# A change to a kernel

A Trainium2 kernel in Tile. Each change is traced through the code before it is run; then its result is given, and at the end why.

## The inputs

From the reference program:

~~~python
D_MODEL = 1024
BATCH = 1
SEQ = 512
DEPTH = 2
DEC_BATCH = 8
DEC_SEQ = 8
PAST_LEN = 4096
PAGE_SIZE = 128
N_A_LAYERS = DEPTH // 2
N_B_LAYERS = DEPTH - N_A_LAYERS
D_RNN = D_MODEL
N_RNN_BLOCKS = 8
RNN_BLOCK = D_RNN // N_RNN_BLOCKS
CONV_WIDTH = 4
RG_C = 8.0
HEAD_DIM = 64
N_HEADS = D_MODEL // HEAD_DIM
N_KV_HEADS = 4
GROUP = N_HEADS // N_KV_HEADS
WINDOW = 128
ROT_DIM = HEAD_DIM // 4
ROPE_THETA = 500000.0
D_FF = ((8 * D_MODEL + 3 * 256 - 1) // (3 * 256)) * 256
EPS = 1e-6
NEG_INF = -1e30
kernel_name = 'yoco_rglru_swa_sink_adaln_step'
_drawn_inputs = setup_inputs
def setup_inputs(seed: int = 0) -> dict:
    key = jax.random.key(seed)
    ks = iter(jax.random.split(key, 32))
    f32 = jnp.float32
    D = D_MODEL
    def nrm(shape, scale):
        return jax.random.normal(next(ks), shape, f32) * scale
    u = jax.random.uniform(next(ks), (N_A_LAYERS, D_RNN), f32, 0.9, 0.999)
    a0 = u ** (1.0 / RG_C)
    rnn_lambda = jnp.log(a0) - jnp.log1p(-a0)
    return {
        'x_prompt': nrm((BATCH, SEQ, D), 1.0),
        'x_sample': nrm((DEC_BATCH, DEC_SEQ, D), 1.0),
        'c_prompt': nrm((BATCH, D), 1.0),
        'c_sample': nrm((DEC_BATCH, D), 1.0),
        'state_conv': nrm((N_A_LAYERS, DEC_BATCH, CONV_WIDTH - 1, D_RNN), 1.0),
        'state_h': nrm((N_A_LAYERS, DEC_BATCH, D_RNN), 0.5),
        'cache_k': nrm((DEC_BATCH, WINDOW, N_KV_HEADS, HEAD_DIM), 1.0),
        'cache_v': nrm((DEC_BATCH, WINDOW, N_KV_HEADS, HEAD_DIM), 1.0),
        'ada_w': nrm((DEPTH, D, 6 * D), 0.5 * D ** -0.5),
        'ada_b': nrm((DEPTH, 6 * D), 0.05),
        'norm_g': 1.0 + nrm((DEPTH, 2, D), 0.02),
        'rnn_w_in': nrm((N_A_LAYERS, D, 2 * D_RNN), D ** -0.5),
        'rnn_conv_w': nrm((N_A_LAYERS, CONV_WIDTH, D_RNN), CONV_WIDTH ** -0.5),
        'rnn_conv_b': nrm((N_A_LAYERS, D_RNN), 0.02),
        'rnn_gate_w': nrm((N_A_LAYERS, N_RNN_BLOCKS, RNN_BLOCK, 2 * RNN_BLOCK), RNN_BLOCK ** -0.5),
        'rnn_gate_b': nrm((N_A_LAYERS, N_RNN_BLOCKS, 2 * RNN_BLOCK), 0.1),
        'rnn_lambda': rnn_lambda,
        'rnn_w_out': nrm((N_A_LAYERS, D_RNN, D), D_RNN ** -0.5),
        'kv_ada_w': nrm((D, 2 * D), 0.5 * D ** -0.5),
        'kv_ada_b': nrm((2 * D,), 0.05),
        'kv_norm_g': 1.0 + nrm((D,), 0.02),
        'w_kv': nrm((D, 2 * N_KV_HEADS * HEAD_DIM), D ** -0.5),
        'attn_w_q': nrm((N_B_LAYERS, D, N_HEADS * HEAD_DIM), D ** -0.5),
        'attn_sinks': nrm((N_B_LAYERS, N_HEADS), 1.0),
        'attn_w_o': nrm((N_B_LAYERS, N_HEADS * HEAD_DIM, D), (N_HEADS * HEAD_DIM) ** -0.5),
        'ffn_w_in': nrm((DEPTH, D, 2 * D_FF), D ** -0.5),
        'ffn_w_out': nrm((DEPTH, D_FF, D), D_FF ** -0.5),
        'final_g': 1.0 + nrm((D,), 0.02),
    }
def setup_inputs(seed=0):
    import zlib
    import numpy as np
    out = dict(_drawn_inputs(seed))
    spreads = {}
    factors = {'norm_g': 2.831, 'kv_norm_g': 8.84, 'attn_sinks': 8.0, 'final_g': 9.779}
    for name, (base, spread) in spreads.items():
        noise = np.random.default_rng([zlib.crc32(name.encode()), seed]).standard_normal(out[name].shape)
        drawn = base * np.exp(spread * noise) if base else spread * noise
        out[name] = __import__('jax').numpy.asarray(drawn.astype(out[name].dtype))
    for name, factor in factors.items():
        out[name] = (out[name] * factor).astype(out[name].dtype)
    return out
~~~

## The kernel

This version passes the check below. Parts that the changes do not touch are left out, as marked.

~~~python
import math
from collections import deque
from contextlib import ExitStack
import numpy as np
import concourse.bass as bass
import concourse.tile as tile
from concourse import mybir
from concourse.masks import make_identity
from concourse._compat import with_exitstack
F32 = mybir.dt.float32
F32R = mybir.dt.float32r
BF16 = mybir.dt.bfloat16
AF = mybir.ActivationFunctionType
ALU = mybir.AluOpType
AX = mybir.AxisListType
P = 128
D = 1024
KC = D // P
DFF = 2816
NF = DFF // P
NB = 8
NT = 8
HP = 256
HC = 288
CW = 300
XW = 303
EPS = 1e-6
# ... lines 28 to 33 stand in the diff
KVSH, KVSC = 6, 7
L1 = 8
TABLES = [("exp", {"Exp", "Tanh"}), ("sigmoid", {"Sigmoid", "Tanh"}), ("sqrt", {"Sqrt"}),
          ("gelu", {"Gelu_apprx_tanh", "Tanh"}), ("silu", {"Silu", "Tanh"})]
FREE_FUNCS = {"Identity", "Copy", "Square"}
def _free(ap):
    n = 1
    for _, c in ap.ap[1:]:
# ... lines 42 to 67 left out
        for name, args, kw in self.chain:
# ... lines 69 to 72 left out
class Recorder:
    def __init__(self, shadow):
        self.shadow = shadow
        self.ops = []
# ... lines 77 to 79 left out
        self.order = {}
        self.bias = 0
# ... lines 82 to 93 left out
        hi = o
        for st, c in ap.ap[1:]:
            hi += abs(st) * (c - 1)
        return ap.tensor.name, p0, p0 + ap.ap[0][1], o * size, (hi + 1) * size
    def add(self, eng, emit, cost, outs, ins, func=None, lat=0):
        op = Op()
        op.i = len(self.ops)
        op.prio = op.i + self.bias
        op.eng, op.emit, op.cost, op.func, op.lat = eng, emit, cost, func, lat
        op.preds, op.succ, op.allocs, op.tiles = set(), [], [], set()
        for ap, wr in [(x, False) for x in ins] + [(x, True) for x in outs]:
            if str(ap.space).endswith(bass.MemoryType.DRAM):
                continue
            n, p0, p1, lo, hi = self.region(ap)
            if _is_psum(ap):
                p0, p1, lo, hi = 0, P, 0, 2048
            op.tiles.add(n)
            h = self.hist.setdefault(n, [])
            if n in self.kind_of and n not in op.allocs:
                op.allocs.append(n)
            keep = []
            for e in h:
                q, ewr, a0, a1, b0, b1 = e
                if (wr or ewr) and q is not op and a0 < p1 and p0 < a1 and b0 < hi and lo < b1:
                    op.preds.add(q)
                    if wr and p0 <= a0 and a1 <= p1 and lo <= b0 and b1 <= hi:
                        continue
                keep.append(e)
            keep.append((op, wr, p0, p1, lo, hi))
            self.hist[n] = keep
        self.ops.append(op)
        return op
    def schedule(self):
        import bisect
        last = {}
# ... lines 129 to 153 left out
        def alloc_time(op, now):
            t = 0.0
            for n in op.allocs:
# ... lines 157 to 159 left out
                sl = slots[k]
# ... lines 161 to 165 left out
                if o[nxt[k]] != n:
                    if len(sl) <= self.kinds[k][1]:
                        return None
                    u = sorted(sl)[self.kinds[k][1]]
                else:
                    u = min(sl)
                t = max(t, u)
            return t
        def lat(p, op):
            if p.eng == op.eng:
# ... lines 176 to 201 stand in the diff
            if best is None:
                raise RuntimeError("no instruction can go: " + str({e: [(o.i, o.allocs) for _, _, o in avail[e][:3]] for e in engs}) + str({k: len(v) for k, v in slots.items()}))
            _, s, op, sw = best
# ... lines 205 to 211 stand in the diff
                    continue
                k = self.kind_of[n]
                c = [u for u in slots[k] if u <= s] or slots[k]
                slots[k].remove(max(c) if c is not slots[k] else min(c))
                got.add(n)
            op.start = s
            if op.lat:
                free[e] = s + op.cost
# ... lines 220 to 224 left out
            for n in op.tiles:
                if n in last:
                    last[n] -= 1
                    rel_at[n] = max(rel_at[n], op.end)
                    if last[n] == 0:
                        slots[self.kind_of[n]].append(rel_at[n] + 100)
            for q in op.succ:
                q.npred -= 1
                q.ready = max(q.ready, op.end + lat(op, q))
# ... lines 234 to 239 stand in the diff
SAME = {"PE": 0.0, "DVE": 60.0, "ACT": 60.0, "POOL": 60.0, "SP": 0.0}
CROSS = {"PE": 200.0, "DVE": 150.0, "ACT": 150.0, "POOL": 150.0, "SP": 0.0}
class Engine:
    def __init__(self, rec, eng, obj):
        self.rec, self.eng, self.obj = rec, eng, obj
    def __getattr__(self, name):
        def call(*args, **kw):
            self.record(name, args, kw)
        return call
    def record(self, name, args, kw):
        eng, obj = self.eng, self.obj
        outs, ins, vals = [], [], list(args) + list(kw.values())
        isap = lambda v: hasattr(v, "ap") and hasattr(v, "tensor")
        first = kw["out"] if "out" in kw else args[0]
        outs.append(first)
        if isap(kw.get("accum_out")):
            outs.append(kw["accum_out"])
        ins = [v for v in vals if isap(v) and not any(v is o for o in outs)]
        f = max([_free(x) for x in outs + ins])
        scal = len([x for x in ins if _free(x) == 1 and len(x.ap) <= 2 and f > 1])
        ps_ = any(_is_psum(x) for x in ins)
        func, lat = None, 0
        if name == "matmul":
            if kw.get("start") is not True:
# ... lines 264 to 270 stand in the diff
            src = args[1]
            n = max(_free(first) * first.ap[0][1], _free(src) * src.ap[0][1])
            cost, lat = (460.0 if eng == "SP" else 1020.0), n * 4 / 360.0 + 5
        elif eng == "ACT":
            cost = (52 if ps_ else 94) + 0.8333 * f + (0, 90, 187)[min(scal, 2)]
            func = str(args[2]).split(".")[-1] if name == "activation" else "Copy"
        elif eng == "DVE":
            if name == "reciprocal":
                cost = 62 + 6.28 * f
            elif name == "memset":
                cost = 20 + 0.5 * f
            else:
# ... lines 283 to 289 stand in the diff
                cost = 260 + 3.33 * f if scal else 95 + 1.05 * f
            else:
                cost = 120 + 3.3 * min(f, 32) + max(f - 32, 0) * 1.1
        self.rec.add(eng, lambda: getattr(obj, name)(*map(real, args), **{k: real(v) for k, v in kw.items()}), cost, outs, ins, func, lat)
class Slots:
    def __init__(self, rec, pool, kind, w, bufs, dt=F32, reserve=2):
        self.rec, self.pool, self.kind, self.w, self.bufs, self.dt, self.reserve = rec, pool, kind, w, bufs, dt, reserve
# ... lines 297 to 306 left out
    def done(self):
        self.kind.live -= 1
@with_exitstack
def trunk_kernel(ctx, tc, a):
    nc = tc.nc
    rec = Recorder(a["shadow"])
    V, S, G, T, Q = (Engine(rec, n, o) for n, o in (("DVE", nc.vector), ("ACT", nc.scalar), ("POOL", nc.gpsimd), ("PE", nc.tensor), ("SP", nc.sync)))
    cp = ctx.enter_context(tc.tile_pool(name="cp", bufs=1))
    pmm = ctx.enter_context(tc.tile_pool(name="pmm", bufs=7, space=bass.MemoryType.PSUM))
    pada = ctx.enter_context(tc.tile_pool(name="pada", bufs=1, space=bass.MemoryType.PSUM))
    def const(shape, name, dt=F32):
        return cp.tile(shape, dt, tag=name, name=name)
    cnt = [0]
    def ps(pool=pmm, tag="mm"):
        cnt[0] += 1
        return rec.tile(pool, tag, 7 if tag == "mm" else 1, 3 if tag == "mm" else 0, [P, 512], F32, f"{tag}{cnt[0]}")
    def aux():
        return ps()
    x = [const([P, KC, HC], f"x{h}") for h in range(2)]
    hkind = [Slots(rec, cp, f"h{h}", KC * 2 * HC, 1) for h in range(2)]
    raws = Slots(rec, cp, "raw", D, NRAW)
    whs = Slots(rec, cp, "wh", D, 2 * NHI, F32R)
    regs = Slots(rec, cp, "reg", 5120, 1)
    sl = Slots(rec, cp, "sl", SLOT, NSL)
    ta = Slots(rec, cp, "ta", SLOT, NTA)
    tb = Slots(rec, cp, "tb", SLOT, NTB)
# ... lines 333 to 342 stand in the diff
    shT = const([P, NB, KC], "shT")
    xtail = const([P, KC, 3], "xtail")
    cvo = const([P, 2, 4, 3, KC], "cvo")
# ... lines 346 to 359 stand in the diff
    c9 = raws()
    cst = [c9.f[0:9, 0:512], c9.f[0:9, 512:1024]]
    for q in range(2):
        Q.dma_start(cst[q][0:1, :], a["c_prompt"][:, q * 512 : q * 512 + 512])
        Q.dma_start(cst[q][1:9, :], a["c_sample"][:, q * 512 : q * 512 + 512])
    vb = [sl() for _ in range(6)]
# ... lines 366 to 379 left out
    adar = regs()
    xt = [adar.f[:, t * D : (t + 1) * D] for t in range(5)]
    for t in (0, 1, 4, 2, 3):
        if t < 4:
            Q.dma_start(xt[t], a["x_prompt"][0, t * P : (t + 1) * P, :])
        else:
            Q.dma_start(xt[t][0:64, :], a["x_sample"].rearrange("b t d -> (b t) d"))
    for q in range(2):
        S.activation(cst[q], cst[q], AF.Silu)
# ... lines 389 to 405 stand in the diff
    cbT = vecT[:, 72:80]
    gbT = vecT[:, 80:96].rearrange("p (n t) -> p n t", t=2)
    lamT = vecT[:, 96:104]
    for t in (0, 1, 4, 2, 3):
        if t < 4:
            for q in range(2):
                pt = aux()
# ... lines 413 to 415 left out
                dst = x[t // 2][:, 4 * q : 4 * q + 4, (t % 2) * P : (t % 2) * P + P]
                src = pt.rearrange("p (k n) -> p k n", k=4)
# ... lines 418 to 421 left out
        else:
            pt = aux()
            for c in range(KC):
                T.transpose(pt[:, c * 64 : (c + 1) * 64], xt[t][0:64, c * P : (c + 1) * P], ident[0:64, 0:64])
            src = pt.rearrange("p (c n) -> p c n", c=KC)
            for h in range(2):
                V.tensor_copy(x[h][:, :, HP:HC], src[:, :, 32 * h : 32 * h + 32])
    def vectors():
        pt = aux()
        T.transpose(pt[:, 0:96], v1[0:96, :], ident[0:96, 0:96])
        T.transpose(pt[:, 128:160], v6[0:32, :], ident[0:32, 0:32])
        V.tensor_copy(abT[:, 0:96], pt[:, 0:96])
        V.tensor_copy(vecT[:, 0:32], pt[:, 128:160])
    def vectors_rest():
        pt = aux()
# ... lines 437 to 439 left out
        pt = aux()
# ... lines 441 to 450 left out
    def decay_rates():
        tw = sl()
        z, neg, msk, scl, p_, w_, w2, s_ = [tw.f[:, 8 * i : 8 * i + 8] for i in range(8)]
        V.tensor_scalar(hgb[:], vecT[:, 80:96], 0.5, None, ALU.mult)
        V.tensor_scalar(neg, lamT, -1.0, None, ALU.mult)
        V.tensor_tensor(z, lamT, neg, ALU.max)
        V.tensor_scalar(z, z, 87.0, None, ALU.min)
        V.memset(scl, 1.0)
        for kk in (64, 32, 16, 8, 4, 2, 1):
            V.tensor_scalar(msk, z, kk * math.log(2.0), None, ALU.is_ge)
            V.scalar_tensor_tensor(z, msk, -kk * math.log(2.0), z, ALU.mult, ALU.add)
            V.tensor_scalar(w_, msk, -1.0, 1.0, ALU.mult, ALU.add)
            V.scalar_tensor_tensor(w_, msk, 2.0 ** -kk, w_, ALU.mult, ALU.add)
            V.tensor_tensor(scl, scl, w_, ALU.mult)
            yield
        V.memset(p_, 1.0)
        for n in range(11, 0, -1):
            V.scalar_tensor_tensor(p_, p_, -1.0 / n, z, ALU.mult, ALU.mult)
            V.tensor_scalar(p_, p_, 1.0, None, ALU.add)
            if n % 2 == 0:
                yield
        V.tensor_tensor(p_, p_, scl, ALU.mult)
        V.tensor_scalar(w_, p_, 2.0, None, ALU.add)
        V.reciprocal(w_, w_)
        V.tensor_tensor(w_, w_, p_, ALU.mult)
        V.tensor_tensor(w2, w_, w_, ALU.mult)
        yield
        V.memset(s_, 1.0 / 17)
        for n in range(15, 0, -2):
            V.tensor_tensor(s_, s_, w2, ALU.mult)
            V.tensor_scalar(s_, s_, 1.0 / n, None, ALU.add)
            if n % 4 == 1:
                yield
        V.scalar_tensor_tensor(s_, s_, 2.0, w_, ALU.mult, ALU.mult)
        V.scalar_tensor_tensor(s_, neg, 0.0, s_, ALU.max, ALU.add)
# ... lines 486 to 569 stand in the diff
        return mods[:, g, c, 1 + 4 * h : 5 + 4 * h].unsqueeze(2).to_broadcast([P, 4, NT])
    def v48(t):
        return t.rearrange("p (b t) -> p b t", b=4)
    def square(h, c):
        if c == 0:
            S.activation(acc[h][:], x[h][:, c, :], AF.Square)
        else:
            s = ta()
# ... lines 578 to 626 stand in the diff
    class Unit:
        def __init__(self, kc, srcs):
            self.kc, self.srcs, self.raw, self.hi, self.lo = kc, srcs, None, None, None
            self.left = 2
    units = []
# ... lines 632 to 645 left out
        u.hi, u.lo = whs(), whs()
# ... lines 647 to 658 left out
    def unit_cols(w, c0, k0=0, kc=KC):
        src = w[k0 * P : (k0 + kc) * P, c0 : c0 + P].rearrange("(k p) n -> p k n", p=P)
        u = Unit(kc, [(ALL, slice(0, kc), ALL, src)])
        units.append(u)
        return u
    def product(o, u, ops, first=True, last=True):
        n = u.kc
        hi, lo = u.hi.r, u.lo.r
        for k in range(n):
            xh, xl = ops[k]
            ks = slice(k * P, (k + 1) * P)
# ... lines 670 to 672 left out
    class Job:
        def __init__(self, cost, run, need=(), drops=(), after=None):
            self.cost, self.run, self.need, self.drops, self.after = cost, run, need, drops, after
    jobs = []
    def linear(u, ops, evac, after=None):
        def run(h):
            o = ps()
            product(o[:, 0:HC], u, ops(h))
            evac(h, o)
        jobs.append(Job(0.369 * u.kc, run, (u,), (u,), after))
    def residual(h, o, c, g, last):
        xp, xs = x[h][:, c, 0:HP], v48(x[h][:, c, HP:HC])
        V.scalar_tensor_tensor(xp, o[:, 0:HP], mp(g, c), xp, ALU.mult, ALU.add)
        t = ta()
        V.tensor_tensor(v48(t.f[:, 0:32]), v48(o[:, HP:HC]), msam(g, c, h), ALU.mult)
        G.tensor_tensor(xs, xs, v48(t.f[:, 0:32]), ALU.add)
        t.done()
        if last:
            square(h, c)
    RN = [[None] * KC, [None] * KC]
# ... lines 693 to 701 stand in the diff
                G.tensor_copy(b[:, 0:3], xtail[:, c, :])
            S.copy(b[:, 3 : 3 + HP], o[:, 0:HP])
            sam = b[:, 259:303].rearrange("p (b t) -> p b t", t=11)
            S.copy(sam[:, :, 3:11], v48(o[:, HP:HC]))
            G.tensor_copy(sam[:, :, 0:3], scv[:, h, :, :, c])
            if h == 0:
                G.tensor_copy(xtail[:, c, :], b[:, 256:259])
            else:
                G.tensor_copy(pco[:, :, c], b[:, 256:259])
            G.tensor_copy(cvo[:, h, :, :, c], sam[:, :, 8:11])
            y = s1.f[:, 0:CW]
# ... lines 713 to 774 stand in the diff
                G.tensor_copy(hA[:, c : c + 1], s0.f[:, 255:256])
            else:
                G.tensor_copy(ho[:, 64 + c : 65 + c], s0.f[:, 255:256])
            G.tensor_copy(
# ... lines 779 to 786 stand in the diff
        T.transpose(t[0:96, 0:P], cvo[:, 0].rearrange("p b w c -> p (b w c)"), ident[:])
        T.transpose(t[0:96, P : 2 * P], cvo[:, 1].rearrange("p b w c -> p (b w c)"), ident[:])
        T.transpose(t[0:24, 2 * P : 3 * P], pco.rearrange("p w c -> p (w c)"), ident[:])
        T.transpose(t[0:72, 3 * P : 4 * P], ho[:], ident[:])
        V.tensor_copy(s.f[0:96, 0:256], t[0:96, 0:256])
        V.tensor_copy(s.f[0:24, 256:384], t[0:24, 256:384])
        V.tensor_copy(s.f[0:72, 384:512], t[0:72, 384:512])
        for h in range(2):
            G.dma_start(a["sample_conv"][0, 4 * h : 4 * h + 4].rearrange("b w (r p) -> (b w r) p", p=P), s.f[0:96, h * P : (h + 1) * P])
        G.dma_start(a["prompt_conv"][0, 0].rearrange("w (r p) -> (w r) p", p=P), s.f[0:24, 256:384])
# ... lines 797 to 807 stand in the diff
            V.tensor_tensor(v[:, 0:HP], v[:, 0:HP], s0.f[:, 0:HP], ALU.mult)
            V.tensor_tensor(v48(v[:, HP:HC]), v48(v[:, HP:HC]),
                            s0.f[:, 259:303].rearrange("p (b t) -> p b t", t=11)[:, :, 0:8], ALU.mult)
            RN[h][c] = sl(F32R), sl(F32R)
            split(RN[h][c][0].r[:, 0:HC], RN[h][c][1].r[:, 0:HC], v)
# ... lines 813 to 820 stand in the diff
            modulated_h(h, gsc, gsh)
        return f
    def rnn_done(h):
# ... lines 824 to 829 stand in the diff
            unit_cols(a["rnn_w_out"][0], m * P),
            lambda h: [(s0.r[:, 0:HC], s1.r[:, 0:HC]) for s0, s1 in RN[h]],
            lambda h, o, m=m: residual(h, o, m, G1, True),
            rnn_done if m == KC - 1 else None,
        )
    def ffn(l, g, after):
# ... lines 836 to 841 left out
        def evac_up(f):
            def run(h, o):
# ... lines 844 to 854 left out
        def outs(f0, n, last):
            def ops(h):
# ... lines 857 to 1019 left out
    def new_stat():
        nstat[0] += 1
        return stat[nstat[0] % 4]
# ... lines 1023 to 1086 left out
    OS = [None, None]
# ... lines 1088 to 1092 left out
    def attn_sample(bl):
        def run(h):
# ... lines 1095 to 1124 left out
            def second():
# ... lines 1126 to 1139 left out
                for j in range(2):
                    r = slice(64 * j, 64 * j + 64)
                    dst = OS[h].f[r, 0:256].rearrange("p (g l b t) -> p g l b t", g=2, l=4, b=4)[:, :, :, bl, :]
                    src = av[r, 0:P].rearrange("p (g j l t) -> p g j l t", g=2, j=2, l=4)[:, :, j]
# ... lines 1144 to 1148 left out
    def attn_fin(h):
        flush(0)
        src = OS[h].f[:, 0:256].rearrange("p (c n) -> p c n", c=KC)
# ... lines 1152 to 1155 left out
        def __init__(self, cost, fa, fb, after=None):
# ... lines 1157 to 1172 left out
        linear(u, hops, lambda h, o, m=m: residual(h, o, m, L1 + G1, True), norm_h(L1 + SC2, L1 + SH2) if m == KC - 1 else None)
    Y = [None, None]
    yt = [None, None]
    def final_chunk(h, c):
# ... lines 1177 to 1180 left out
        t = aux()
        for b in range(2):
            T.transpose(t[:, b * P : (b + 1) * P], x[h][:, c, b * P : (b + 1) * P], ident[:])
        T.transpose(t[0:32, 2 * P : 3 * P], x[h][:, c, HP:HC], ident[:])
        cs = slice(c * P, (c + 1) * P)
        S.copy(yt[h][0][:, cs], t[:, 0:P])
        V.tensor_copy(yt[h][1][:, cs], t[:, P : 2 * P])
# ... lines 1188 to 1237 stand in the diff
    n = len(jobs)
    while ib < n:
        if ia < n and ca - cb_ < LAG:
            j = jobs[ia]
            miss = [u for u in j.need if u.hi is None]
            if len(miss) + nhi[0] <= NHI:
                for _ in miss:
# ... lines 1245 to 1250 left out
                ca += j.cost
                ia += 1
                load_more()
                if nconv[0] < len(units) and nhi[0] < NHI and nload[0] > nconv[0]:
                    nxt = units[nconv[0]]
                    if ia < n and nxt in jobs[ia].need:
                        convert()
# ... lines 1258 to 1266 stand in the diff
        j.run(1)
        if j.after:
            j.after(1)
        for u in j.drops:
            drop(u)
        cb_ += j.cost
# ... lines 1273 to 1315 left out
def kernel(**inputs):
# ... lines 1317 to 1320 left out
    data = {name: np.ascontiguousarray(inputs[name]) for name in _INS}
# ... lines 1322 to 1330 left out
    aps["shadow"] = [other.tile_pool(name="shadow", bufs=1).__enter__(),
                     other.tile_pool(name="shadowp", bufs=1, space=bass.MemoryType.PSUM).__enter__()]
# ... lines 1333 to 1336 left out
~~~

## The check

Each version is built for the chip and then run in the instruction-level simulator with its race detector on. The run must end, and the outputs must be finite and agree with the reference within bounds. A version can fail by a data race, a semaphore race, a deadlock, NaN or inf, wrong values, a read of memory that it has not written, or a refusal by the build. The simulator fills memory that was never written with NaN and refuses most reads of bytes that still belong to an earlier tile. Tile gives a tile its slot at its first write; tiles of one tag take their slots in the order in which the code first writes them, while other ready work may be reordered; a deadlock over slots is found when the kernel is built. The race detector takes semaphore waits and drains, with what follows from them, as order. Queue order serves between TensorE's matmuls and transposes, except in the row-tile case below; on another engine it does not order a compute instruction's write after an earlier compute instruction's read, whatever the distance. It also counts as data races, when nothing orders them, two engines on one PSUM bank and 32-partition quadrant, reads included; two matmuls from different row tiles of one tiling mode into one bank and quadrant; and two Pool instructions in which different Q7 cores both read or both write the same 16 partitions, the cores being counted from each operand's start partition. A wait on an engine's compute instruction covers its earlier compute instructions. Most reads of SBUF or PSUM bytes last written under another tensor's name are refused, padding included.

## Change 1, to the kernel above

~~~diff
--- before.py
+++ after.py
@@ -28,6 +28,12 @@
 SLOT = 304
 LAG = 9.5
 NHI = 5
+ADA = 0.56
+SWW = 2500.0
+BETA = 1.0
+SPW = 100
+RNN = "x0 x1 x2 g0 g1 x3 y0 y1 x4 g2 g3 x5 y2 y3 x6 g4 g5 x7 y4 y5 g6 g7 y6 y7"
+LOOK = {"PE": 24, "DVE": 24, "ACT": 24, "POOL": 24, "SP": 24}
 NRAW = 3
 NSL, NTA, NTB, NTD = 37, 5, 5, 5
 SH1, SC1, G1, SH2, SC2, G2 = range(6)
@@ -176,26 +182,35 @@
                 return SAME[p.eng]
             return CROSS[p.eng]
         n_left = len(self.ops)
+        sp = deque(o.i for o in self.ops if o.eng == "SP")
+        done = set()
         while n_left:
             best = None
+            while sp and sp[0] in done:
+                sp.popleft()
+            sp_next = sp[0] if sp else 0
             for e in engs:
                 f = free[e]
                 pick = None
                 seen = 0
                 for pr, i, op in avail[e]:
+                    if e == "SP" and i > sp_next + SPW:
+                        break
                     at = alloc_time(op, f) if op.allocs else 0.0
                     if at is None:
                         seen += 1
-                        if seen > 24:
+                        if seen > LOOK[e]:
                             break
                         continue
                     s = max(f, op.ready, at)
                     sw = e == "ACT" and op.func and op.func not in FREE_FUNCS and (table[0] is None or op.func not in TABLES[table[0]][1])
-                    key = (max(s, f + 1e-9), 1 if sw else 0, pr) if s > f else (f, 1 if sw else 0, pr)
+                    if sw:
+                        s = max(s, f + 1283)
+                    key = (s + (SWW if sw else 0) + BETA * pr, pr)
                     if pick is None or key < pick[0]:
                         pick = (key, s, op, sw)
                     seen += 1
-                    if seen > 24:
+                    if seen > LOOK[e]:
                         break
                 if pick and (best is None or pick[1] < best[1]):
                     best = pick
@@ -205,7 +220,6 @@
             e = op.eng
             avail[e].remove((op.prio, op.i, op))
             if sw:
-                s += 1283
                 table[0] = next(j for j, (_, fs) in enumerate(TABLES) if op.func in fs)
             for n in op.allocs:
                 if n in got:
@@ -234,6 +248,7 @@
                 if q.npred == 0:
                     push(q)
             out.append(op)
+            done.add(op.i)
             n_left -= 1
         out.sort(key=lambda o: (o.start, o.i))
         return out
@@ -264,7 +279,9 @@
                 ins.append(first)
             n = _free(first)
             dt = args[2].dtype
-            cost = max(n, 256) / 2.4 + 3 if dt == F32R else (25 if dt == BF16 else max(213.0, n * 4 / 2.4))
+            cost = max(n, 256) / 2.4 + 3 if dt == F32R else max(213.0, n * 4 / 2.4)
+            if first.ap[0][1] == 32 and args[1].ap[0][1] == P and n >= P:
+                cost = n / 2.4 + 30
         elif name == "transpose":
             cost = 107.0
         elif name == "dma_start":
@@ -283,7 +300,7 @@
                 cost = 67 + 1.0417 * f + (61 if scal and name == "scalar_tensor_tensor" else 0)
         else:
             if name == "tensor_tensor":
-                cost = 145 + 2.11 * f
+                cost = 145 + (165 if ALU.pow in vals else 2.11) * f
             elif name == "memset":
                 cost = 35 + 0.83 * f
             elif name == "tensor_scalar":
@@ -333,10 +350,11 @@
     td = Slots(rec, cp, "td", SLOT, NTD)
     ident = const([P, P], "ident")
     ones = const([P, P], "ones")
-    eps = const([P, 1], "eps")
     mods = const([P, 14, KC, 9], "mods")
     acc = [const([P, HC], f"acc{h}") for h in range(2)]
     rstd = acc
+    tst = [const([P, 6], f"tst{h}") for h in range(2)]
+    mhalf = const([P, 4], "mhalf")
     abT = const([P, 112], "abT")
     vecT = const([P, 104], "vecT")
     scv = const([P, 2, 4, 3, KC], "scv")
@@ -346,14 +364,15 @@
     pco = const([P, 3, KC], "pco")
     ho = const([P, 72], "ho")
     hA = const([P, KC], "hA")
-    sT = const([P, KC, 9], "sT")
-    cb = const([P, KC, 27], "cb", BF16)
+    cz = const([P, KC, 32], "cz")
     sp2 = const([P, KC], "sp2")
     nsp4 = const([P, KC], "nsp4")
     hgb = const([P, 16], "hgb")
     make_identity(nc, ident)
     nc.gpsimd.memset(ones[:], 1.0)
-    nc.gpsimd.memset(eps[:], EPS)
+    nc.gpsimd.memset(mhalf[:], -0.5)
+    for t in tst:
+        nc.gpsimd.memset(t[:], 1.0)
     def split(hi, lo, v):
         S.copy(hi, v)
         V.tensor_tensor(lo, v, hi.bitcast(F32), ALU.subtract)
@@ -389,17 +408,9 @@
     pt = aux()
     for k in range(KC):
         T.transpose(pt[:, k * 16 : k * 16 + 9], cst[k // 4][:, (k % 4) * P : (k % 4) * P + P], ident[0:9, 0:9])
-    V.tensor_copy(sT[:], pt[:, 0:128].rearrange("p (k s) -> p k s", k=KC)[:, :, 0:9])
     c9.done()
-    cst_ = whs()
-    cs3 = cst_.r.rearrange("p (k n) -> p k n", k=KC)
-    csf = cst_.f.rearrange("p (k n) -> p k n", k=KC)
-    G.memset(csf, 0.0)
-    split(cs3[:, :, 0:9], cs3[:, :, 9:18], sT[:])
-    for j in range(3):
-        V.tensor_copy(cb[:, :, 9 * j : 9 * j + 9], sT[:])
-        if j < 2:
-            V.tensor_tensor(sT[:], sT[:], cb[:, :, 9 * j : 9 * j + 9], ALU.subtract)
+    G.memset(cz[:], 0.0)
+    V.tensor_copy(cz[:, :, 0:9], pt[:, 0:128].rearrange("p (k s) -> p k s", k=KC)[:, :, 0:9])
     ngT = vecT[:, 0:32].rearrange("p (l n c) -> p l n c", l=2, n=2)
     kvgT = vecT[:, 32:40]
     cwT = vecT[:, 40:72].rearrange("p (w c) -> p w c", w=4)
@@ -486,84 +497,61 @@
         V.tensor_scalar(sp2[:], s_, 2.0, None, ALU.mult)
         V.tensor_scalar(nsp4[:], s_, -4.0, None, ALU.mult)
         tw.done()
-    def triple(t):
-        return t[:, 0:1024], t[:, 1024:2048], t[:, 2048:2560].bitcast(BF16)
-    adas = [hkind[h]() for h in range(2)]
-    ada_bufs = [triple(adar.f[:, 0:2560]), triple(adar.f[:, 2560:5120])]
-    start_raw = [t.f[:, 2048 * i : 2048 * i + 2048] for t in adas for i in range(2)]
-    def ada_src(g, c):
+    def ada_src(g, c, n, k0):
+        rows = slice(k0 * P, (k0 + 4) * P)
         if g in (KVSH, KVSC):
             o = (g - 6) * D + c * P
-            return a["kv_ada_w"][:, o : o + P]
+            return a["kv_ada_w"][rows, o : o + n].rearrange("(k p) n -> p k n", p=P)
         l, w = (0, g) if g < 6 else (1, g - L1)
-        return a["ada_w"][l][:, w * D + c * P : w * D + c * P + P]
-    order = [(g, c) for g in (SC1, SH1, G1, SC2, SH2, G2, KVSC, KVSH) for c in range(KC)]
-    order += [(L1 + g, c) for g in (SC1, SH1, G1, SC2, SH2, G2) for c in range(KC)]
+        o = w * D + c * P
+        return a["ada_w"][l][rows, o : o + n].rearrange("(k p) n -> p k n", p=P)
     gains = {SC1: ngT[:, 0, 0], SC2: ngT[:, 0, 1], KVSC: kvgT, L1 + SC1: ngT[:, 1, 0], L1 + SC2: ngT[:, 1, 1]}
-    def ada_load(u, bufs, n):
-        g, c = order[u]
-        Q.dma_start(bufs[n][0].rearrange("p (k n) -> p k n", k=KC), ada_src(g, c).rearrange("(k p) n -> p k n", p=P))
-    def tops(t):
-        return t.bitcast(BF16).rearrange("p (n two) -> p n two", two=2)[:, :, 1]
-    def ada_split(u, bufs, n, eng):
-        w, r1, w3 = bufs[n]
-        eng.tensor_tensor(r1, w, tops(w), ALU.subtract)
-        V.tensor_tensor(w3, r1, tops(r1), ALU.subtract)
-    ada_ps = [None]
-    def ada_mm(u, bufs, n):
-        g, c = order[u]
-        if c == 0:
-            ada_ps[0] = ps(pada, "ada")
-        o = ada_ps[0]
-        w, r1, w3 = bufs[n]
-        parts = (tops(w), tops(r1), w3)
-        for k in range(KC):
-            for j, p in enumerate(parts):
-                T.matmul(o[:, 32 * c : 32 * c + 27], p[:, k * P : (k + 1) * P], cb[:, k, :],
-                         start=(k == 0 and j == 0), stop=(k == KC - 1 and j == 2))
-        if c == KC - 1:
-            ada_evac(g, o, 0, KC, 3)
-    def ada_evac(g, o, c0, n, t):
+    def ada_part(o, w, q):
+        for j in range(4):
+            T.matmul(o[32 * j : 32 * j + 32, :], cz[:, 4 * q + j, :], w[:, j, :], start=q == 0, stop=q == 1)
+    def ada_sum(g, c0, n, o):
+        t = aux()
+        for i in range(0, n, 2):
+            s = ta()
+            S.copy(s.f[:, 0:256], o[:, i * P : i * P + 256])
+            for j in range(2):
+                T.transpose(t[:, (i + j) * P : (i + j + 1) * P], s.f[:, j * P : (j + 1) * P], ident[:])
+            s.done()
         m = mods[:, g, c0 : c0 + n]
-        V.tensor_reduce(
-            m, o[:, 32 * c0 : 32 * (c0 + n)].rearrange("p (c n) -> p c n", c=n)[:, :, 0 : 9 * t].rearrange("p c (t b) -> p c b t", t=t),
-            AX.X, ALU.add,
-        )
+        V.tensor_reduce(m, t[:, 0 : n * P].rearrange("p (c t b) -> p c b t", c=n, t=4)[:, :, 0:9, :], AX.X, ALU.add)
         ab = g * KC + c0 if g < 6 else (96 + (g - 6) * KC + c0 if g < L1 else 48 + (g - L1) * KC + c0)
         bias = abT[:, ab : ab + n]
         V.tensor_tensor(m, m, bias.unsqueeze(2).to_broadcast([P, n, 9]), ALU.add)
         if g in gains:
             V.scalar_tensor_tensor(m, m, 1.0, gains[g][:, c0 : c0 + n].unsqueeze(2).to_broadcast([P, n, 9]), ALU.add, ALU.mult)
     def ada_start():
-        o = ps(pada, "ada")
-        vectors()
-        nbuf = len(start_raw)
-        seq = [(g, c) for c in range(0, KC, 2) for g in (SC1, SH1)]
-        for i, (g, c) in enumerate(seq):
-            w = start_raw[i % nbuf].rearrange("p (k n) -> p k n", k=KC)
-            src = a["ada_w"][0][:, g * D + c * P : g * D + c * P + 2 * P]
-            Q.dma_start(w, src.rearrange("(k p) n -> p k n", p=P))
-            acc_ = ps()
-            for q in range(2):
-                hi, lo = whs(), whs()
-                rw = start_raw[i % nbuf][:, q * D : (q + 1) * D]
-                S.copy(hi.r, rw)
-                (G if (2 * i + q) % 3 == 1 else V).tensor_tensor(lo.r, rw, hi.f, ALU.subtract)
-                for k in range(4):
-                    ks = slice(k * 2 * P, (k + 1) * 2 * P)
-                    for j, part in enumerate((hi, lo)):
-                        T.matmul(acc_[:, 0 : 2 * P], cs3[:, 4 * q + k, :], part.r[:, ks], start=(q == 0 and k == 0 and j == 0),
-                                 stop=(q == 1 and k == 3 and j == 1))
-                hi.done()
-                lo.done()
-            t = ta()
-            S.copy(t.f[0:18, 0:256], acc_[0:18, 0:256])
-            og = o[:, 0:256] if g == SC1 else o[:, 256:512]
-            for j in range(2):
-                T.transpose(og[:, 32 * (c + j) : 32 * (c + j) + 18], t.f[0:18, j * P : (j + 1) * P], ident[0:18, 0:18])
-            t.done()
-            ada_evac(g, og, c, 2, 2)
-        cst_.done()
+        for c in range(0, KC, 2):
+            for g in (SC1, SH1):
+                o = ps()
+                for q in range(2):
+                    b = whs(F32)
+                    w = b.f.rearrange("p (k n) -> p k n", k=4)
+                    Q.dma_start(w, ada_src(g, c, 2 * P, 4 * q))
+                    ada_part(o[:, 0 : 2 * P], w, q)
+                    b.done()
+                ada_sum(g, c, 2, o)
+    seq = [(g, c) for g in (G1, SC2, SH2, G2, KVSC, KVSH) + tuple(L1 + g for g in (SC1, SH1, G1, SC2, SH2, G2)) for c in (0, 4)]
+    ada_next, ada_ps = [0], [None]
+    ada_bufs = [adar.f[:, 2048 * i : 2048 * i + 2048].rearrange("p (k n) -> p k n", k=4) for i in range(2)]
+    def ada_step():
+        u = ada_next[0]
+        if u < 2 * len(seq):
+            g, c = seq[u // 2]
+            Q.dma_start(ada_bufs[u % 2], ada_src(g, c, 4 * P, 4 * (u % 2)))
+        if 1 <= u <= 2 * len(seq):
+            v = u - 1
+            if v % 2 == 0:
+                ada_ps[0] = ps(pada, "ada")
+            ada_part(ada_ps[0], ada_bufs[v % 2], v % 2)
+            if v % 2:
+                ada_sum(*seq[v // 2], 4, ada_ps[0])
+        ada_next[0] += 1
+        return u == 2 * len(seq)
     def mp(g, c):
         return mods[:, g, c, 0:1]
     def msam(g, c, h):
@@ -578,49 +566,47 @@
             S.activation(s.f[:, 0:HC], x[h][:, c, :], AF.Square)
             V.tensor_tensor(acc[h][:], acc[h][:], s.f[:, 0:HC], ALU.add)
             s.done()
+    TOK = [slice(0, P), slice(P, 2 * P), slice(2 * P, HC)]
     def stats(h):
         pt = aux()
-        T.matmul(pt[:, 0:HC], ones[:], acc[h][:], start=True, stop=True)
-        rstd_of(h, pt)
-    def rstd_of(h, pt):
-        S.activation(rstd[h][:], pt[:, 0:HC], AF.Sqrt, bias=eps[:], scale=1.0 / D)
-        V.reciprocal(rstd[h][:], rstd[h][:])
-    def modulated(h, gsc, gsh, dst, sam=None):
+        st, rs = tst[h][:, 0:3], tst[h][:, 3:6]
+        for t, ts in enumerate(TOK):
+            T.matmul(pt[0 : ts.stop - ts.start, t : t + 1], acc[h][:, ts], ones[:, 0:1], start=True, stop=True)
+        V.tensor_scalar(st[:, 0:2], pt[:, 0:2], 1.0 / D, EPS, ALU.mult, ALU.add)
+        V.tensor_scalar(st[0:32, 2:3], pt[0:32, 2:3], 1.0 / D, EPS, ALU.mult, ALU.add)
+        G.tensor_tensor(rs, st, mhalf[:, 0:3], ALU.pow)
+        dg = ta()
+        o = aux()
+        for t, ts in enumerate(TOK):
+            n = ts.stop - ts.start
+            if t == 1:
+                S.activation(dg.f[0:n, ts], ident[0:n, 0:n], AF.Copy, scale=rs[0:n, t : t + 1])
+            else:
+                V.tensor_scalar(dg.f[0:n, ts], ident[0:n, 0:n], rs[0:n, t : t + 1], None, ALU.mult)
+            T.matmul(o[:, ts], ones[0:n, :], dg.f[0:n, ts], start=True, stop=True)
+        dg.done()
+        S.copy(rstd[h][:], o[:, 0:HC])
+    def modulated(h, gsc, gsh, dst):
         for c in range(KC):
-            hi, lo = [y[:, 0:HP] for y in dst(c)]
+            hi, lo = dst(c)
             t, u = ta(), tb()
-            n, v = t.f[:, 0:HP], u.f[:, 0:HP]
+            n, v = t.f[:, 0:HC], u.f[:, 0:HC]
             e = G if c % 3 == 2 else V
-            e.tensor_tensor(n, x[h][:, c, 0:HP], rstd[h][:, 0:HP], ALU.mult)
-            S.activation(v, n, AF.Identity, bias=mp(gsh, c), scale=mp(gsc, c))
+            e.tensor_tensor(n, x[h][:, c, :], rstd[h][:], ALU.mult)
+            S.activation(v[:, 0:HP], n[:, 0:HP], AF.Identity, bias=mp(gsh, c), scale=mp(gsc, c))
+            e.tensor_tensor(v48(v[:, HP:HC]), v48(n[:, HP:HC]), msam(gsc, c, h), ALU.mult)
+            e.tensor_tensor(v48(v[:, HP:HC]), v48(v[:, HP:HC]), msam(gsh, c, h), ALU.add)
             S.copy(hi, v)
             e.tensor_tensor(lo, v, hi.bitcast(F32), ALU.subtract)
             t.done()
             u.done()
-        t = tb()
-        y = t.f[:, 0:256].rearrange("p (c n) -> p c n", c=KC)
-        rs = rstd[h][:, HP:HC].unsqueeze(1).to_broadcast([P, KC, 32])
-        G.tensor_tensor(y, x[h][:, :, HP:HC], rs, ALU.mult)
-        def b4(t):
-            return t.rearrange("p c (b t) -> p c b t", b=4)
-        bc = lambda g: mods[:, g, :, 1 + 4 * h : 5 + 4 * h].unsqueeze(3).to_broadcast([P, KC, 4, NT])
-        G.tensor_tensor(b4(y), b4(y), bc(gsc), ALU.mult)
-        G.tensor_tensor(b4(y), b4(y), bc(gsh), ALU.add)
-        if sam is None:
-            for c in range(KC):
-                hi, lo = dst(c)
-                G.tensor_copy(hi[:, HP:HC], y[:, c, :])
-                G.tensor_tensor(lo[:, HP:HC], y[:, c, :], hi[:, HP:HC].bitcast(F32), ALU.subtract)
-        else:
-            split(sam[0], sam[1], y)
-        t.done()
     H = [None, None]
     def h4r(h):
         return H[h].r.rearrange("p (c s n) -> p c s n", c=KC, s=2)
     def modulated_h(h, gsc, gsh):
         H[h] = hkind[h](F32R)
         v = h4r(h)
-        modulated(h, gsc, gsh, lambda c: (v[:, c, 0, :], v[:, c, 1, :]), (v[:, :, 0, HP:HC], v[:, :, 1, HP:HC]))
+        modulated(h, gsc, gsh, lambda c: (v[:, c, 0, :], v[:, c, 1, :]))
     def hops(h):
         v = h4r(h)
         return [(v[:, k, 0, :], v[:, k, 1, :]) for k in range(KC)]
@@ -693,9 +679,10 @@
     w_in = a["rnn_w_in"][0]
     def evac_xr(c):
         def f(h, o):
-            s0, s1 = sl(), sl()
-            RN[h][c] = (s0, s1, sl())
-            b = s0.f
+            b_ = td()
+            s1 = sl()
+            RN[h][c] = s1
+            b = b_.f
             if h == 0:
                 G.memset(b[:, 0:3], 0.0)
             else:
@@ -713,62 +700,50 @@
             S.activation(y, b[:, 0:CW], AF.Identity, bias=cbT[:, c : c + 1], scale=cwT[:, 0, c : c + 1])
             for w in range(1, 4):
                 V.scalar_tensor_tensor(y, b[:, w : w + CW], cwT[:, w, c : c + 1], y, ALU.mult, ALU.add)
+            b_.done()
         return f
-    for c in range(KC):
-        linear(unit_cols(w_in, c * P), hops, evac_xr(c))
     gw = a["rnn_gate_w"][0]
     ug = [Unit(KC, [(ALL, slice(0, KC), ALL, gw[:, :, t * P : (t + 1) * P].rearrange("n p d -> p n d"))]) for t in range(2)]
-    units.extend(ug)
-    def gates(c0):
+    def gates(c):
         def run(h):
-            for c in range(c0, c0 + 2):
-                s0, s1 = RN[h][c][:2]
-                xc = s1.f[:, 0:CW]
-                xh, xl = ta(F32R), tb(F32R)
-                S.copy(xh.r[:, 0:CW], xc)
-                G.tensor_tensor(xl.r[:, 0:CW], xc, xh.f[:, 0:CW], ALU.subtract)
-                ks = slice(c * P, (c + 1) * P)
-                os_ = []
-                for u in ug:
-                    o = ps()[:, 0:CW]
-                    hi, lo = u.hi.r, u.lo.r
-                    T.matmul(o, hi[:, ks], xh.r[:, 0:CW], start=True, stop=False)
-                    T.matmul(o, hi[:, ks], xl.r[:, 0:CW], start=False, stop=False)
-                    T.matmul(o, lo[:, ks], xh.r[:, 0:CW], start=False, stop=True)
-                    os_.append(o)
-                xh.done()
-                xl.done()
-                r, i = ta(), tb()
-                sa = RN[h][c][2]
-                S.activation(r.f[:, 0:CW], os_[0], AF.Tanh, bias=hgb[:, 2 * c : 2 * c + 1], scale=0.5)
-                S.activation(i.f[:, 0:CW], os_[1], AF.Tanh, bias=hgb[:, 2 * c + 1 : 2 * c + 2], scale=0.5)
-                S.activation(s0.f[:, 0:CW], r.f[:, 0:CW], AF.Tanh, bias=sp2[:, c : c + 1], scale=sp2[:, c : c + 1])
-                S.activation(sa.f[:, 0:CW], r.f[:, 0:CW], AF.Exp, bias=nsp4[:, c : c + 1], scale=nsp4[:, c : c + 1])
-                G.tensor_scalar(sa.f[:, 0:CW], sa.f[:, 0:CW], 1.0, 1.0, ALU.mult, ALU.add)
-                V.scalar_tensor_tensor(xc, i.f[:, 0:CW], 1.0, xc, ALU.add, ALU.mult)
-                r.done()
-                i.done()
-        return run
-    def pads(y):
-        return y[:, 256:300].rearrange("p (b t) -> p b t", t=11)[:, :, 2]
-    def scans(h):
-        for c in range(KC):
-            s0, s1, sa = RN[h][c]
-            t, ix, b = s0.f[:, 0:CW], s1.f[:, 0:CW], sa.f[:, 0:CW]
-            q_, d_ = ta(), tb()
-            sq, d = q_.f[:, 0:CW], d_.f[:, 0:CW]
-            S.activation(sq, t, AF.Sqrt)
-            V.scalar_tensor_tensor(d, t, 1.0, b, ALU.add, ALU.mult)
-            G.tensor_scalar(d, d, -0.5, 2.0, ALU.mult, ALU.add)
-            V.tensor_tensor(b, b, d, ALU.mult)
-            V.scalar_tensor_tensor(sq, sq, 0.5, ix, ALU.mult, ALU.mult)
-            V.tensor_tensor(sq, sq, b, ALU.mult)
+            s1 = RN[h][c]
+            xc = s1.f[:, 0:CW]
+            xh, xl = ta(F32R), tb(F32R)
+            S.copy(xh.r[:, 0:CW], xc)
+            G.tensor_tensor(xl.r[:, 0:CW], xc, xh.f[:, 0:CW], ALU.subtract)
+            ks = slice(c * P, (c + 1) * P)
+            os_ = []
+            for u in ug:
+                o = ps()[:, 0:CW]
+                hi, lo = u.hi.r, u.lo.r
+                T.matmul(o, hi[:, ks], xh.r[:, 0:CW], start=True, stop=False)
+                T.matmul(o, lo[:, ks], xh.r[:, 0:CW], start=False, stop=False)
+                T.matmul(o, hi[:, ks], xl.r[:, 0:CW], start=False, stop=True)
+                os_.append(o)
+            xh.done()
+            xl.done()
+            s0, sa = sl(), sl()
+            RN[h][c] = s0
+            r_, i_ = ta(), tb()
+            r, i, t, b = [y.f[:, 0:CW] for y in (r_, i_, s0, sa)]
+            S.activation(r, os_[0], AF.Tanh, bias=hgb[:, 2 * c : 2 * c + 1], scale=0.5)
+            S.activation(i, os_[1], AF.Tanh, bias=hgb[:, 2 * c + 1 : 2 * c + 2], scale=0.5)
+            S.activation(t, r, AF.Tanh, bias=sp2[:, c : c + 1], scale=sp2[:, c : c + 1])
+            S.activation(b, r, AF.Exp, bias=nsp4[:, c : c + 1], scale=nsp4[:, c : c + 1])
+            G.tensor_scalar(b, b, 1.0, 1.0, ALU.mult, ALU.add)
+            V.scalar_tensor_tensor(xc, i, 1.0, xc, ALU.add, ALU.mult)
+            S.activation(r, t, AF.Sqrt)
+            V.scalar_tensor_tensor(i, t, 1.0, b, ALU.add, ALU.mult)
+            G.tensor_scalar(i, i, -0.5, 2.0, ALU.mult, ALU.add)
+            V.tensor_tensor(b, b, i, ALU.mult)
+            V.scalar_tensor_tensor(r, r, 0.5, xc, ALU.mult, ALU.mult)
+            V.tensor_tensor(r, r, b, ALU.mult)
             G.tensor_scalar(b, b, 1.0, -1.0, ALU.mult, ALU.add)
             G.memset(pads(b), 0.0)
-            G.tensor_copy(pads(sq), shT[:, 4 * h : 4 * h + 4, c])
-            V.tensor_tensor_scan(s0.f[:, 0:CW], b, sq, 0.0 if h == 0 else hA[:, c : c + 1], ALU.mult, ALU.add)
-            q_.done()
-            d_.done()
+            G.tensor_copy(pads(r), shT[:, 4 * h : 4 * h + 4, c])
+            V.tensor_tensor_scan(t, b, r, 0.0 if h == 0 else hA[:, c : c + 1], ALU.mult, ALU.add)
+            r_.done()
+            i_.done()
             s1.done()
             sa.done()
             if h == 0:
@@ -779,8 +754,9 @@
                 ho[:, 0:64].rearrange("p (b c) -> p b c", c=KC)[:, 4 * h : 4 * h + 4, c],
                 s0.f[:, 259:303].rearrange("p (b t) -> p b t", t=11)[:, :, 7],
             )
-        if h == 1:
-            state_out()
+        return run
+    def pads(y):
+        return y[:, 256:300].rearrange("p (b t) -> p b t", t=11)[:, :, 2]
     def state_out():
         s = raws()
         t = aux()
@@ -797,11 +773,9 @@
         G.dma_start(a["sample_h"][0].rearrange("b (r p) -> (b r) p", p=P), s.f[0:64, 384:512])
         G.dma_start(a["prompt_h"][0, 0].rearrange("(r p) -> r p", p=P), s.f[64:72, 384:512])
         s.done()
-    for c0 in range(0, KC, 2):
-        jobs.append(Job(1.5, gates(c0), ug if c0 == 0 else (), ug if c0 == 6 else (), scans if c0 == 6 else None))
     def evac_yg(c):
         def f(h, o):
-            s0 = RN[h][c][0]
+            s0 = RN[h][c]
             t = ta()
             v = t.f[:, 0:HC]
             S.activation(v, o[:, 0:HC], AF.Gelu_apprx_tanh)
@@ -813,8 +787,17 @@
             s0.done()
             t.done()
         return f
-    for c in range(KC):
-        linear(unit_cols(w_in, D + c * P), hops, evac_yg(c))
+    for w in RNN.split():
+        c = int(w[1:])
+        if w[0] == "x":
+            linear(unit_cols(w_in, c * P), hops, evac_xr(c))
+        elif w[0] == "y":
+            linear(unit_cols(w_in, D + c * P), hops, evac_yg(c))
+        else:
+            first, last = ug[0] not in units, w == RNN.split("g")[-1].split()[0].join(("g", ""))
+            if first:
+                units.extend(ug)
+            jobs.append(Job(0.75, gates(c), ug if first else (), ug if last else ()))
     def norm_h(gsc, gsh):
         def f(h):
             stats(h)
@@ -824,6 +807,8 @@
         for s0, s1 in RN[h]:
             s0.done()
             s1.done()
+        if h == 1:
+            state_out()
         norm_h(SC2, SH2)(h)
     for m in range(KC):
         linear(
@@ -1188,50 +1173,34 @@
         S.copy(yt[h][2][0:32, cs], t[0:32, 2 * P : 3 * P])
     def final_norm(h):
         pt = aux()
-        st = new_stat()
+        st, rs = tst[h][:, 0:3], tst[h][:, 3:6]
         gfin = Y[h][:, 3 * D : 4 * D]
+        for t, ts in enumerate(TOK):
+            T.matmul(pt[0 : ts.stop - ts.start, t : t + 1], acc[h][:, ts], ones[:, 0:1], start=True, stop=True)
+        V.tensor_scalar(st[:, 0:2], pt[:, 0:2], 1.0 / D, EPS, ALU.mult, ALU.add)
+        V.tensor_scalar(st[0:32, 2:3], pt[0:32, 2:3], 1.0 / D, EPS, ALU.mult, ALU.add)
+        G.tensor_tensor(rs, st, mhalf[:, 0:3], ALU.pow)
         for t in range(3):
             n = P if t < 2 else 32
-            T.matmul(pt[0:n, 2 * t : 2 * t + 1], acc[h][:, t * P : t * P + n], ones[:, 0:1], start=True, stop=True)
-            sd, rs = st[0:n, t : t + 1], st[0:n, 4 + t : 5 + t]
-            S.activation(sd, pt[0:n, 2 * t : 2 * t + 1], AF.Sqrt, bias=eps[0:n, :], scale=1.0 / D)
-            V.reciprocal(rs, sd)
             y = yt[h][t][0:n, :]
-            V.scalar_tensor_tensor(y, y, rs, gfin[0:n, :], ALU.mult, ALU.mult)
+            V.scalar_tensor_tensor(y, y, rs[0:n, t : t + 1], gfin[0:n, :], ALU.mult, ALU.mult)
             if t < 2:
                 Q.dma_start(a["y_prompt"][0, h * HP + t * P : h * HP + (t + 1) * P, :], y)
             else:
                 Q.dma_start(a["y_sample"][4 * h : 4 * h + 4].rearrange("b t d -> (b t) d"), y)
     ffn(1, L1 + G2, final_norm)
     for h in range(2):
-        pt = ps()
         for c in range(KC):
-            s = ta()
-            S.activation(s.f[:, 0:HC], x[h][:, c, :], AF.Square)
-            T.matmul(pt[:, 0:HC], ones[:], s.f[:, 0:HC], start=c == 0, stop=c == KC - 1)
-            s.done()
-        rstd_of(h, pt)
-    nstart = 16
+            square(h, c)
+        stats(h)
+    vectors()
     ada_start()
     vectors_rest()
     for h in range(2):
-        adas[h].done()
         modulated_h(h, SC1, SH1)
-    ada_next = [nstart]
     setup = [False]
-    def ada_step():
-        u = ada_next[0]
-        if u < len(order):
-            ada_load(u, ada_bufs, u % 2)
-            ada_split(u, ada_bufs, u % 2, G)
-        if nstart <= u - 1 < len(order):
-            ada_mm(u - 1, ada_bufs, (u - 1) % 2)
-        if u <= len(order):
-            ada_next[0] += 1
-        elif not setup[0]:
-            setup[0] = True
-            attn_setup()
     rates = decay_rates()
+    pace = [0.0]
     load_more()
     ia = ib = 0
     ca = cb_ = 0.0
@@ -1258,9 +1227,12 @@
                 for _ in range(4):
                     next(rates, None)
                 if j.need:
-                    ada_step()
-                    if ia % 8 == 0:
-                        ada_step()
+                    pace[0] += ADA
+                    while pace[0] >= 1 and not setup[0]:
+                        pace[0] -= 1
+                        if ada_step():
+                            setup[0] = True
+                            attn_setup()
                 continue
         assert ib < ia
         j = jobs[ib]
~~~

### Trace

1. Hunks in order.
- Constants: `ADA`, `SWW`, `BETA`, `SPW`, `RNN` and `LOOK` are added.
- `schedule`: an SP window, a new pick key, and the table load counted inside the pick.
- Costs: fp32 column-tile matmul and Pool `pow`.
- Consts: `eps`, `sT` and `cb` go; `tst` [P,6] x2, `mhalf` [P,4] and `cz` [P,8,32] come.
- adaLN: the bf16 split is replaced by fp32 matmuls into partitions 32j of one bank, then transposes and a reduce; tags `wh`, `ta`, `mm`, `ada`.
- `stats`: token-major sums, `pow` on Pool, and a broadcast through a diagonal.
- `modulated`: sample columns are handled per chunk.
- RNN: the conv input moves to tag `td`, gates and scan merge per chunk, and the jobs follow the string `RNN`. `state_out` moves to `rnn_done(1)`.
- `final_norm` takes the new statistics. `ada_step` is paced by `ADA`.

2. Scheduler. Can the SP window stop everything? The break needs `i > sp_next + SPW`, and `sp_next` itself never meets that. With a nonzero `bias`, priority order could put a far op in front; the printed lines set it only to 0, and others are left out. `s = max(s, f + 1283)` raises a start time only, so successors still start at `op.ready` or later.

3. `ada_part`. For j=0..3 and q=0, `o[32 * j : 32 * j + 32, :]` takes `cz[:, j, :]` (K=128, M=32) and `w[:, j, :]`, with 256 columns at the start and 512 later, so at most one bank. Does one start wipe another group's bits? The Trainium skill (PSUM) says the clear covers the bank times the written quadrants, and each j owns its quadrant. q=1 has start False and adds. Start partitions 0, 32, 64 and 96 are legal column tiles, and every matmul uses all rows, so no two row tiles meet.

4. `ada_sum`. All 128 partitions of `o` are written. After a transpose, column 32t+b holds the partial of row group t and sample b; `"p (c t b) -> p c b t"` with t=4, limited to b<9, sums the four. `cz` columns 9..31 are zero from `G.memset(cz[:], 0.0)`. A `wh` tile holds 4*256 = 1024 floats, which is exactly D. `vectors()` now stands before `ada_start()`, so `abT` and `ngT` exist for SC1 and SH1.

5. `stats`. `st[:, 2]` on partitions 32..127 is read by `pow` but never written by the DVE. `nc.gpsimd.memset(t[:], 1.0)` wrote it, and `mhalf` is filled too. Pool touches only SBUF here. The diagonal is [n,n], and the product with `ones[0:n, :]` gives `rs` of token j in column j. The three starts in one bank use disjoint columns and nothing accumulates. `acc` is overwritten by `S.copy(rstd[h][:], ...)` after the matmuls that read it, and the recorder keeps that edge.

6. `modulated`. `v` 0:256 comes from ACT and 256:288 from two products with `msam`; `hi` and `lo` then cover all 288 columns. Every byte of H that `hops` reads is written.

7. `ada_step` pace. When are SC2 and SH2 needed? In `after(0)` of the w_out job m=7. Earlier jobs with `need` are 16 x/y, one g and 7 w_out, 24 in all, and 24*0.56 = 13.44 gives 13 steps, u=0..12. The last SH2 half is summed at v=11, u=12, so it arrives just in time. G2 finishes at u=16, during the FFN; how its jobs are grouped is left out. Setup falls at u=48, after 88 such jobs.

8. Job order. `RNN` begins x0 x1 x2 g0 g1. `last` evaluates to "g7", so `ug` drops there. At g0, ca is 3*0.369*8 = 8.86 < 9.5, four units are live and one is missing, 5 <= NHI, so g0 runs on half 0 as the fourth job. `xtail` and `hA` are written by half 0 before half 1 reads them. Over the RNN jobs `sl` peaks near 16+17 = 33 of 37. `td` is 304 wide for 303 columns, all of them written.

9. What else does `gates(0)` read? `bias=hgb[...]`, `bias=sp2[:, c : c + 1], scale=sp2[...]`, and the Exp with `nsp4`. Who writes them? Only the generator `decay_rates`: `hgb` before its first yield, and `sp2` and `nsp4` by the two lines after its last one. Is it finished by g0?
- Yields: the kk loop gives 7.
- The n loop from 11 to 1 yields at 10, 8, 6, 4, 2: 5, making 12.
- One follows `w2`: 13.
- The loop 15, 13, ..., 1 yields at 13, 9, 5, 1: 4, making 17.

So the 18th `next` reaches the writes.

10. How many `next` calls precede g0? The printed loop does `for _ in range(4): next(rates, None)` at the end of each half-0 job, after the job has run. After x0 there are 4, after x1 8, after x2 12. g0 then records its activations with the generator stopped at yield 12, still before `V.tensor_tensor(p_, p_, scl, ALU.mult)`. After g0 there are 16, so g1 reads the same unwritten tiles. The 18th call comes after g1. In the earlier order all eight x jobs came first, giving 32 calls, so the gates found both tiles written.

11. Could the list scheduler repair this? `add` makes edges in program order. The ACT read of `sp2` enters `hist` first, with no writer before it; the later DVE write overlaps it and takes the read as a predecessor. The write is therefore always emitted after the read. No memset fills `sp2` or `nsp4` in the printed code: the const block only allocates them. The half-1 branch advances no generator. Lines 1245 to 1250 are left out; nothing printed suggests an extra advance there.

12. The remaining places. The merged scan algebra equals the old one term by term: (t+1)*b, then -0.5 and +2, then b-1 for the decay. `state_out` in `rnn_done(1)` follows every write of `ho`, `cvo` and `pco`. The new consts add about 0.4 KiB net, a small growth.

13. Weighing. The column tiles, the statistics and the ada pace hold. The read of `sp2` and `nsp4` by `gates(0)` on half 0 precedes their only write on every schedule, because the dependency runs the wrong way. Those tiles have no slot or data at that point, so the forecast is a refused read of never-written memory. NaN in the Tanh and Exp results would be the same fault seen later.

Verdict before the run: it reads memory that it has not written, or goes out of bounds (chance of passing: 6 in 100).

### Result

The version read memory that it had not written, or went out of bounds.

~~~text
RuntimeError: Attempt to read data for sbuf tensor sp2_84 (id: 26) accessed memory that's uninitialized
~~~

## Trying a fix

Steps 9 to 11 already found this fault. The message's tensor `sp2_84` is `sp2`, read by the Tanh of `gates(0)` after only 12 `next` calls, while its write needs the 18th; `nsp4` is exposed alike. The generator must finish before g0 is recorded.

~~~diff
--- before.py
+++ after.py
@@ -1225,5 +1225,5 @@
                     if ia < n and nxt in jobs[ia].need:
                         convert()
-                for _ in range(4):
+                for _ in range(8):
                     next(rates, None)
                 if j.need:
~~~

After x0, x1 and x2 the generator has had 24 calls, more than the 18 that it needs, so `sp2` and `nsp4` are written before g0 records its reads. The work stays on the DVE and its one `sl` tile is released earlier, so no space is added. `lamT` is filled by `vectors_rest` beforehand. What remains is a fault later in the merged scans, the paced adaLN or `final_norm` that the first refusal hid; the trace found none. Chance of passing: 85 in 100.

The patched version passed the check.

The run confirms that with eight calls per job the generator has finished by g0, and that no second fault showed in simulation; the patched version was not run on a chip. The patch cures the fault. It records the decay work over three jobs instead of five. That `vectors_rest` fills `lamT` rests on its left-out lines; the printed code shows only that it is called before the job loop. The cure still hangs on a count: an `RNN` with a g after two x jobs would have 16 calls, too few. Draining `rates` before the loop would remove that tie.

## Why change 1 failed

A read of a tile that only recorded instructions write needs an earlier recorded write. This rule comes from `add`, which draws its edges in recording order, and the runs bear it out. Before the change all eight x jobs stood ahead of the gates, so 32 calls covered the 18 that the last writes need. By the code, a chip would take leftover SBUF bytes as scale and bias in the first gates and give wrong values (not run).

The trace in hindsight. Steps 9 to 11 decided it, and their counts hold. The `ada` pace also recounts: 24 jobs give 13 steps, and setup comes after 88. Step 6 miscalls one operation: columns 256:288 of `v` come from one product with `msam(gsc, c, h)` and one sum with `msam(gsh, c, h)`, not from two products. The slip does not touch its conclusion that all 288 columns are written.

The failing run fits the doubt over lines 1245 to 1250: no hidden advance reached `sp2` in time. Step 2 left `bias` open and step 7 left the FFN grouping open. The failing run reached the simulator, so the SP window did not stop the scheduler; it does not settle the FFN grouping. The pass of the patched version, which leaves the scheduler, the column tiles, `stats` and `ADA` alone, shows no fault there in simulation; on a chip they are not run.

To carry over. When a change reorders jobs while a generator that writes their constants is advanced a fixed number of steps per job, count its yields up to the last write. Compare that with the calls made before the first job that reads the constants.
